# A change to a kernel

A Trainium2 kernel in Tile. Each change is traced through the code before it is run; then its result is given, and at the end why.

## The inputs

From the reference program:

~~~python
D_MODEL = 1024
BATCH = 1
SEQ = 512
DEPTH = 2
N_MIXERS = 2
N_SSM_LAYERS = (DEPTH + 1) // 2
N_ATTN_LAYERS = DEPTH // 2
N_SUB = 3
D_FF = 2816
SSM_EXPAND = 2
D_INNER = SSM_EXPAND * D_MODEL
SSM_HEADDIM = 64
SSM_HEADS = D_INNER // SSM_HEADDIM
SSM_GROUPS = 4
SSM_STATE = 128
CONV_WIDTH = 3
CHUNK = 128
CONV_CH = D_INNER + 2 * SSM_GROUPS * SSM_STATE
SSM_IN = D_INNER + CONV_CH + 2 * SSM_HEADS
DA_HEADS = 8
DA_HEAD_DIM = 64
DA_V_DIM = 2 * DA_HEAD_DIM
DA_QK = DA_HEADS * 2 * DA_HEAD_DIM
DA_QKV = 2 * DA_QK + DA_HEADS * DA_V_DIM
Q_BLOCK = 128
ALPHA = (2 * DEPTH) ** 0.25
BETA = (8 * DEPTH) ** -0.25
LN_EPS = 1e-5
kernel_name = "hybrid_ssd_diffattn_macaron_deepnorm_adaln"
_drawn_inputs = setup_inputs
def setup_inputs(seed: int = 0) -> dict:
    key = jax.random.key(seed)
    ks = jax.random.split(key, 24)
    f32 = jnp.float32
    nrm = lambda k, s, sc: jax.random.normal(k, s, f32) * sc
    NS, NA, H = N_SSM_LAYERS, N_ATTN_LAYERS, SSM_HEADS
    dt0 = jnp.exp(jax.random.uniform(ks[12], (NS, 2, H), f32) * (math.log(0.1) - math.log(0.001)) + math.log(0.001))
    return {
        "x": nrm(ks[0], (BATCH, SEQ, D_MODEL), 1.0),
        "c": nrm(ks[1], (BATCH, D_MODEL), 1.0),
        "ada_w": nrm(ks[2], (DEPTH, D_MODEL, N_SUB * 3 * D_MODEL), 0.1 * D_MODEL ** -0.5),
        "ada_b": nrm(ks[3], (DEPTH, N_SUB * 3 * D_MODEL), 0.01),
        "ln_g": 1.0 + nrm(ks[4], (DEPTH, N_SUB, D_MODEL), 0.01),
        "ln_b": nrm(ks[5], (DEPTH, N_SUB, D_MODEL), 0.01),
        "ffn_w_gate": nrm(ks[6], (DEPTH, 2, D_MODEL, D_FF), D_MODEL ** -0.5),
        "ffn_w_up": nrm(ks[7], (DEPTH, 2, D_MODEL, D_FF), D_MODEL ** -0.5),
        "ffn_w_down": nrm(ks[8], (DEPTH, 2, D_FF, D_MODEL), BETA * D_FF ** -0.5),
        "ssm_w_in": nrm(ks[9], (NS, D_MODEL, SSM_IN), D_MODEL ** -0.5),
        "ssm_conv_w": nrm(ks[10], (NS, CONV_WIDTH, CONV_CH), CONV_WIDTH ** -0.5),
        "ssm_conv_b": nrm(ks[11], (NS, CONV_CH), 0.01),
        "ssm_dt_bias": dt0 + jnp.log(-jnp.expm1(-dt0)),
        "ssm_a_log": jnp.log(jax.random.uniform(ks[13], (NS, 2, H), f32, 1.0, 16.0)),
        "ssm_d": 1.0 + nrm(ks[14], (NS, H), 0.01),
        "ssm_norm_g": 1.0 + nrm(ks[15], (NS, D_INNER), 0.01),
        "ssm_w_out": nrm(ks[16], (NS, D_INNER, D_MODEL), BETA * D_INNER ** -0.5),
        "attn_w_qkv": nrm(ks[17], (NA, D_MODEL, DA_QKV), D_MODEL ** -0.5),
        "attn_lambda": nrm(ks[18], (NA, 4, DA_HEAD_DIM), 0.1),
        "attn_subln_g": 1.0 + nrm(ks[19], (NA, DA_V_DIM), 0.01),
        "attn_w_out": nrm(ks[20], (NA, DA_HEADS * DA_V_DIM, D_MODEL), BETA * (DA_HEADS * DA_V_DIM) ** -0.5),
    }
def setup_inputs(seed=0):
    import zlib
    import numpy as np
    out = dict(_drawn_inputs(seed))
    spreads = {}
    factors = {'ada_b': 4.031, 'ssm_conv_b': 8.0, 'ssm_d': 8.0, 'ssm_norm_g': 8.0, 'attn_subln_g': 8.0}
    for name, (base, spread) in spreads.items():
        noise = np.random.default_rng([zlib.crc32(name.encode()), seed]).standard_normal(out[name].shape)
        drawn = base * np.exp(spread * noise) if base else spread * noise
        out[name] = __import__('jax').numpy.asarray(drawn.astype(out[name].dtype))
    for name, factor in factors.items():
        out[name] = (out[name] * factor).astype(out[name].dtype)
    return out
~~~

## The kernel

This version passes the check below. Parts that the changes do not touch are left out, as marked.

~~~python
import math
from contextlib import ExitStack
import numpy as np
import concourse.bass as bass
import concourse.tile as tile
from concourse import mybir
F32 = mybir.dt.float32
F32R = mybir.dt.float32r
AF = mybir.ActivationFunctionType
ALU = mybir.AluOpType
P = 128
T = 512
D = 1024
KT = D // P
FT = 22
FPARTS = (8, 7, 7)
NA = 32
NRW = 6
NG = 4
NREP = 16
NST = 128
ALPHA = 4.0 ** 0.25
EPS = 1e-5
LAM_INIT = 0.8 - 0.6 * math.exp(-0.3 * 1)
FULL = ((0, T),)
HALVES = ((0, T // 2), (T // 2, T))
H = T // 2
C_ADB = 0
C_LNG = 144
C_LNB = 192
C_CW = 240
C_CB = 312
C_NG = 336
C_SG = 352
C_D = 353
NPAR = 369
SYNC = mybir.DependencyInfo(mybir.DependencyClass.Sync, mybir.DependencyReason.DATA)
NOSYNC = mybir.DependencyInfo(mybir.DependencyClass.NoSync, mybir.DependencyReason.DATA)
def hybrid_trunk(tc, xT, cb, par, cst, adaw, wgu, wdn0, wdn1, wdn2, wdt, win, wso, wqk, wv, wao, dist_in, dtp, lam_in, out):
    nc = tc.nc
    ctx = ExitStack()
    wdn = (wdn0, wdn1, wdn2)
    cp = ctx.enter_context(tc.tile_pool(name="cp", bufs=1))
    ap = ctx.enter_context(tc.tile_pool(name="ap", bufs=NA))
    tp = ctx.enter_context(tc.tile_pool(name="tp", bufs=6))
    wp = ctx.enter_context(tc.tile_pool(name="wp", bufs=3))
    sp = ctx.enter_context(tc.tile_pool(name="sp", bufs=2))
    ps = ctx.enter_context(tc.tile_pool(name="ps", bufs=4, space=bass.MemoryType.PSUM))
    BANKS = {"acc": 4, "mid": 2, "ln": 2}
    def big(dt=F32, name="big"):
        return ap.tile([P, T], dt, tag="a", name=name)
    def tmp(name="tmp"):
        return tp.tile([P, T], F32, tag="t", name=name)
    def acc(tag="acc"):
        return ps.tile([P, T], F32, tag=tag, name=tag, bufs=BANKS[tag])
    cond = cp.tile([P, D], F32, name="cond")
    nc.sync.dma_start(cond, cb.broadcast_to([P, D]))
    nc.scalar.activation(cond, cond, AF.Silu)
    pars = cp.tile([P, NPAR], F32, name="pars")
    csts = cp.tile([P, 2, P], F32, name="csts")
    ident, ones = csts[:, 0, :], csts[:, 1, :]
    invd = cp.tile([P, 1], F32, name="invd")
    nc.gpsimd.memset(invd, 1.0 / D)
    invg = cp.tile([P, 1], F32, name="invg")
    nc.gpsimd.memset(invg, 1.0 / 512)
    inve = cp.tile([P, 1], F32, name="inve")
    nc.gpsimd.memset(inve, 1.0 / P)
    mhalf = cp.tile([P, 4], F32, name="mhalf")
    nc.gpsimd.memset(mhalf, -0.5)
    def pc(c, n=1):
        return pars[:, c : c + n]
    fifth, at = [None], [0]
    def load(src, n=1024):
        at[0] = (at[0] + 1) % 5
        if fifth[0] is not None and at[0] == 0:
            raw = fifth[0].tile([P, 1024], F32, tag="raw5", name="raw", bufs=1)
        else:
            raw = wp.tile([P, 1024], F32, tag="raw", name="raw", bufs=4)
        nc.sync.dma_start(raw[:, :n], src)
        return raw[:, :n]
# ... lines 81 to 84 left out
    def split(raw, where=None, home=None):
        n = raw.shape[-1]
        if where == "a":
            hi, lo = [], []
            for o in range(0, n, T):
                r = raw[:, o : o + T]
                h, l = big(F32R, "wah"), big(F32R, "wal")
                x = nc.scalar.activation(h, r, AF.Copy)
                y = nc.vector.tensor_tensor(out=l, in0=r, in1=h.bitcast(F32), op=ALU.subtract)
                for a, b in zip((x, y), behind):
                    tc.add_manual_dep(a.ins, b.ins.name, NOSYNC, reason="inputs before weights")
                hi.append(h)
                lo.append(l)
            return [(hi[c // T][:, c % T : c % T + P], lo[c // T][:, c % T : c % T + P]) for c in range(0, n, P)]
        hi, lo = ring(home)
        nc.scalar.activation(hi[:, :n], raw, AF.Copy)
        nc.vector.tensor_tensor(out=lo[:, :n], in0=raw, in1=hi[:, :n].bitcast(F32), op=ALU.subtract)
        return Unit(hi, lo, n)
    def ring(home=None):
        pool = home or wp
        if home is None and extra[0] is not None:
            turn[0] ^= 1
            pool = extra[0] if turn[0] else wp
        return pool.tile([P, 1024], F32R, tag="wh", name="wh"), pool.tile([P, 1024], F32R, tag="wl", name="wl")
    class Unit:
        def __init__(self, hi, lo, n):
            self.hi, self.lo, self.n = hi, lo, n
        def __getitem__(self, s):
            if isinstance(s, slice):
                return [self[k] for k in range(*s.indices(self.n // P))]
            return self.hi[:, s * P : (s + 1) * P], self.lo[:, s * P : (s + 1) * P]
        def cols(self, a, b):
            return self.hi[:, a:b], self.lo[:, a:b]
    def split_act(src, scale=None):
        hi, lo = big(F32R, "hi"), big(F32R, "lo")
        split_into(hi, lo, src, scale)
        return hi, lo
    def split_into(hi, lo, src, scale=None):
        if scale is None:
            x = nc.scalar.activation(hi, src, AF.Copy)
            y = nc.vector.tensor_tensor(out=lo, in0=src, in1=hi.bitcast(F32), op=ALU.subtract)
            return x, y
        else:
            nc.scalar.activation(hi, src, AF.Copy, scale=scale)
            nc.vector.scalar_tensor_tensor(
                out=lo, in0=src, scalar=scale, in1=hi.bitcast(F32), op0=ALU.mult, op1=ALU.subtract
            )
    last_mm, gate = [None], [None]
    def gated(x):
        if gate[0] is not None:
            tc.add_manual_dep(x.ins, gate[0].ins.name, NOSYNC, reason="behind a projection")
        return x
    def shut():
        gate[0] = last_mm[0]
    def mm3(o, terms, after=None, start=True):
        n, j, last = 3 * len(terms), 0, None
        for wh, wl, uh, ul in terms:
            for a, b in ((wh, uh), (wh, ul), (wl, uh)):
                last = nc.tensor.matmul(o, lhsT=a, rhs=b, start=start and j == 0, stop=j == n - 1, skip_group_check=not start)
                if j == 0 and after is not None:
                    tc.add_manual_dep(last.ins, after.ins.name, NOSYNC, reason="one accumulation group per bank")
                j += 1
        return last
    def proj(o, w, u, m=P, cols=FULL, prev=None):
        for a, b in cols:
            prev = mm3(
                o[:m, a:b], [(w[k][0], w[k][1], u[k][0][:, a:b], u[k][1][:, a:b]) for k in range(len(u))], prev
            )
        last_mm[0] = prev
        return prev
    mods = [cp.tile([P, 72], F32, name=f"mods{l}") for l in range(2)]
    def ada_unit(l, j):
        raw = load(adaw[l, j])
        nc.vector.scalar_tensor_tensor(
            out=raw, in0=raw, scalar=1.0, in1=cond, op0=ALU.mult, op1=ALU.mult,
            accum_out=mods[l][:, j : j + 1],
        )
    onep, shift, gvec, lnG, lnB, lnag, lnab = {}, {}, {}, {}, {}, {}, {}
    def vec(name):
        return cp.tile([P, KT], F32, name=name)
    def mod_cols(t, n, ty, add, d0=0, d1=KT):
        l, s = divmod(n, 3)
        j = s * 24 + ty * 8
        nc.vector.scalar_tensor_tensor(
            out=t[:, d0:d1], in0=mods[l][:, j + d0 : j + d1], scalar=add,
            in1=pc(C_ADB + l * 72 + j + d0, d1 - d0), op0=ALU.add, op1=ALU.add,
        )
        return t
    def make_shift_scale(n):
        shift[n] = mod_cols(vec(f"sh{n}"), n, 0, 0.0)
        onep[n] = mod_cols(vec(f"sc{n}"), n, 1, 1.0)
        m = n - 1
        g, b = pc(C_LNG + m * 8, KT), pc(C_LNB + m * 8, KT)
# ... lines 178 to 180 left out
        nc.vector.tensor_tensor(out=lnB[m], in0=onep[n], in1=b, op=ALU.mult)
        nc.vector.tensor_tensor(out=lnB[m], in0=lnB[m], in1=shift[n], op=ALU.add)
        lnag[m] = vec(f"lnag{m}")
        x = nc.vector.tensor_scalar(out=lnag[m], in0=g, scalar1=ALPHA, scalar2=None, op0=ALU.mult)
        lnab[m] = vec(f"lnab{m}")
        y = nc.vector.tensor_scalar(out=lnab[m], in0=b, scalar1=ALPHA, scalar2=None, op0=ALU.mult)
        for a in (x, y):
            tc.add_manual_dep(a.ins, first_ln[0].ins.name, NOSYNC, reason="not before the first inputs")
    def make_gate(n):
        gvec[n] = mod_cols(vec(f"gv{n}"), n, 2, 1.0)
        if n % 3 != 1:
            nc.vector.tensor_scalar(out=gvec[n], in0=gvec[n], scalar1=0.5, scalar2=None, op0=ALU.mult)
    def ada_stream(l, js):
        for j in js:
            ada_unit(l, j)
            if (j + 1) % 8 == 0:
                s, ty = divmod(j // 8, 3)
                n = l * 3 + s
                if ty == 1 and n > 0:
                    make_shift_scale(n)
                elif ty == 2:
                    make_gate(n)
            yield
    def advance(g, n):
        for _ in range(n):
            if g is None or next(g, "end") == "end":
                return
    def rstd(st, n):
        t = sp.tile([P, 4], F32, tag="rv", name="rv")
        nc.vector.tensor_scalar(out=t[:, :n], in0=st, scalar1=EPS, scalar2=None, op0=ALU.add)
        r = sp.tile([P, 4], F32, tag="rr", name="rr")
        nc.gpsimd.tensor_tensor(out=r[:, :n], in0=t[:, :n], in1=mhalf[:, :n], op=ALU.pow)
        return r
    def bcast_cols(o, cols):
        for j in range(cols.shape[-1]):
            gated(nc.tensor.transpose(o[:, j * P : (j + 1) * P], cols[:, j : j + 1].broadcast_to([P, P]), ident))
    resid = cp.tile([P, KT, T], F32, name="resid")
    res = [resid[:, d, :] for d in range(KT)]
    onesd = cp.tile([P, P], F32, name="onesd")
    nc.gpsimd.memset(onesd, 1.0 / D)
    onesn = cp.tile([P, P], F32R, name="onesn")
    nc.vector.tensor_scalar(out=onesn, in0=onesd, scalar1=float(D // P), scalar2=None, op0=ALU.mult)
    def two(x):
        return x.unsqueeze(1).broadcast_to([P, 2, x.shape[-1]])
    u_pairs = {}
    def u_tiles():
        pairs = [
            tuple(ap.tile([P, 2, T], F32R, tag="u", name=x, bufs=KT) for x in ("uh", "ul")) for _ in range(KT // 2)
        ]
        u = [tuple(x[:, e, :] for x in pairs[d // 2]) for d in range(KT) for e in (d % 2,)]
        u_pairs[id(u)] = pairs
        return u
    class LN:
        def __init__(self, n):
            self.n = n
            self.u = None
        def shift(self):
            pm = acc("ln")
            z0 = tp.tile([P, T], F32R, tag="t", name="z0")
            nc.scalar.activation(z0, res[0], AF.Copy)
            nc.tensor.matmul(pm, lhsT=onesn, rhs=z0, start=True, stop=True)
            m0 = ap.tile([P, T], F32, tag="l", name="m0", bufs=3)
            nc.scalar.activation(m0, pm, AF.Copy)
            for d in range(0, KT, 2):
                pair = resid[:, d : d + 2, :]
                nc.vector.tensor_tensor(out=pair, in0=pair, in1=two(m0), op=ALU.subtract)
                yield
        def feed(self, d, a, b):
            z = res[d][:, a:b]
            if d == 0:
                self.sc = ap.tile([P, T], F32, tag="l", name="sc", bufs=3)
                self.ss = ap.tile([P, T], F32, tag="l", name="ss", bufs=3)
                nc.scalar.activation(self.ss[:, a:b], z, AF.Square)
                return
            sq = sp.tile([P, T], F32, tag="sq", name="sq")
            nc.scalar.activation(sq[:, a:b], z, AF.Square)
            c0 = res[0] if d == 1 else self.sc
            nc.vector.tensor_tensor(out=self.sc[:, a:b], in0=c0[:, a:b], in1=z, op=ALU.add)
            nc.vector.tensor_tensor(out=self.ss[:, a:b], in0=self.ss[:, a:b], in1=sq[:, a:b], op=ALU.add)
        def stats(self, a, b):
            n, m = self.n, (b - a) // P
            st = acc("ln")
            mb = acc("mid")[:, : b - a]
            nc.tensor.matmul(mb, lhsT=onesd, rhs=self.sc[:, a:b], start=True, stop=True)
            for q, c0 in enumerate((self.sc, self.ss)):
                for j in range(m):
                    o = a + j * P
                    nc.tensor.matmul(
                        st[:, q * m + j : q * m + j + 1], lhsT=c0[:, o : o + P], rhs=invd, start=True, stop=True
                    )
            rb = acc("ln")[:, : b - a]
            sv = sp.tile([P, 4], F32, tag="sv", name="sv")
            nc.vector.tensor_copy(sv[:, :m], st[:, :m])
            vr = sp.tile([P, 4], F32, tag="vr", name="vr")
            nc.vector.scalar_tensor_tensor(
                out=vr[:, :m], in0=sv[:, :m], scalar=-1.0, in1=sv[:, :m], op0=ALU.mult, op1=ALU.mult
            )
            nc.vector.scalar_tensor_tensor(
                out=vr[:, :m], in0=st[:, m : 2 * m], scalar=EPS, in1=vr[:, :m], op0=ALU.add, op1=ALU.add
            )
            r = sp.tile([P, 4], F32, tag="rr", name="rr")
# ... lines 282 to 287 left out
        def normalize(self, a, b, rb):
# ... lines 289 to 305 left out
            for d in range(0, KT, 2):
# ... lines 307 to 309 left out
                for e in range(2):
                    G, B = lnG[n][:, d + e : d + e + 1], lnB[n][:, d + e : d + e + 1]
# ... lines 312 to 320 left out
        def residual(self):
            n = self.n
            def mk(d):
                return lambda: nc.scalar.activation(
                    res[d], res[d], AF.Identity, bias=lnab[n][:, d : d + 1], scale=lnag[n][:, d : d + 1]
                )
            later.extend(mk(d) for d in range(KT) if n < 5)
    later = []
    def scale_residual(k=KT):
        for f in later[:k]:
            f()
        del later[:k]
    def add_res(d, pd, n, a, b):
        nc.vector.scalar_tensor_tensor(
            out=res[d][:, a:b], in0=pd[:, a:b], scalar=gvec[n][:, d : d + 1], in1=res[d][:, a:b],
            op0=ALU.mult, op1=ALU.add,
        )
    next_u = [None]
    def first_units(n):
        if n == 1:
            src = [win[e] for e in range(2)]
        elif n == 4:
            src = [wqk[0, e] for e in range(2)]
        else:
            src = [wgu[{2: 1, 3: 2, 5: 3}[n], j // 2, j % 2] for j in range(3)]
        return [split(load(x), "a") for x in src]
    def down_units(n, u, units, ln=None, KEEP=4):
        last = ln is not None
        keep = []
        for ld in units:
            for d, w in ld():
                if last and d >= KT - KEEP:
                    keep.append((d, w))
                    continue
                pd = acc()
                proj(pd, w, u)
                add_res(d, pd, n, 0, T)
                if last:
                    ln.feed(d, 0, T)
            yield
        if last:
            finish(n, ln, [(d, w, u) for d, w in keep])
    def finish(n, ln, keep, begun={}):
        norm = None
        for a, b in HALVES:
            for d, w, u in keep:
                if a == 0 and d in begun:
                    pd, k0 = begun[d]
                    last_mm[0] = mm3(pd[:, a:b], [(*w[k], *(x[:, a:b] for x in u[k])) for k in range(k0, len(u))], start=False)
                else:
                    pd = acc()
                    proj(pd, w, u, cols=((a, b),))
                add_res(d, pd, n, a, b)
                ln.feed(d, a, b)
                advance(norm, 2)
            advance(norm, KT)
            norm = ln.normalize(a, b, ln.stats(a, b))
        advance(norm, KT)
        next_u[0] = ln.u
        ln.residual()
    def merged_units(n, ln, old, wo, wn, home):
        half = len(old)
        for q in range(2):
            w = split(load(wo[q]))
            for e in range(2):
                pd, d = acc(), 2 * q + e
                proj(pd, w[e * 4 : e * 4 + 4], old)
                add_res(d, pd, n, 0, T)
                if d == 0:
                    shifting = ln.shift()
                advance(shifting, 1)
                yield
        w0 = {2: split(load(wo[2]), home=home[0])}
        begun = {}
        for e in range(2):
            pd = acc("mid")
            proj(pd, w0[2][e * 4 : e * 4 + 4], old, cols=HALVES[:1])
            begun[4 + e] = (pd, half)
            yield
        new = yield
        for q in range(2):
            w = split(load(wn[q]))
            for e in range(2):
                pd, d = acc(), 2 * q + e
                proj(pd, w[e * 4 : e * 4 + 4], new)
                add_res(d, pd, n, 0, T)
                ln.feed(d, 0, T)
        keep = []
        for q in range(2, 4):
            w1 = split(load(wn[q]), home=home[q - 1])
            if q == 3:
                w0[3] = split(load(wo[3]), home=home[3])
            for e in range(2):
                c = slice(e * 4, e * 4 + 4)
                keep.append((2 * q + e, w0[q][c] + w1[c], old + new))
        finish(n, ln, keep, begun)
    def send(g, x):
        try:
            g.send(x)
        except StopIteration:
            pass
    def input_forms(u):
        for k in range(4):
# ... lines 424 to 432 left out
            def half(x, j):
                return tuple(y[:, j * H : (j + 1) * H] for y in x)
# ... lines 435 to 438 left out
    def weight_forms(g, u):
        h = T
        direct, s75, s63 = ring(), ring(), ring()
        one = tuple(extra[0].tile([P, T], F32R, tag=x, name=x, bufs=2) for x in ("w4h", "w4l"))
        def parts(x, r):
            nc.scalar.activation(x[0], r, AF.Copy)
            nc.vector.tensor_tensor(out=x[1], in0=r, in1=x[0].bitcast(F32), op=ALU.subtract)
# ... lines 446 to 454 left out
        def blocks(x, j):
            return [(x[0][:, c : c + P], x[1][:, c : c + P]) for c in range(j * h, (j + 1) * h, P)]
# ... lines 457 to 460 left out
    def seven(raw_g, raw_u, forms, hs):
        w = weight_forms(raw_g, raw_u)
        def product(j, o, **kw):
            return mm3(o, [(*w[j][k], *forms[k][j]) for k in range(4)], **kw)
        A, B, C = acc(), acc(), acc("mid")
# ... lines 466 to 486 left out
    def ffn(n, stream=None, per=(0, 0, 0), pre=None, first7=FT):
        forms, making = [], None
        ln, shifting = LN(n), None
        sc = ExitStack()
        extra[0] = fifth[0] = sc.enter_context(tc.tile_pool(name=f"wx{n}", bufs=3))
        idx = {0: 0, 2: 1, 3: 2, 5: 3}[n]
        u = next_u[0]
        f = 0
        pre = pre or first_units(n)
        for pi, nf in enumerate(FPARTS):
            hs = []
            open7 = None
            for _ in range(nf):
                if f >= first7:
                    g = seven(load(wgu[idx, f, 0]), load(wgu[idx, f, 1]), forms, hs)
                    next(g)
                    advance(shifting, 1)
                    if open7 is not None:
                        next(open7, None)
                    next(g)
                    open7 = g
                    f += 1
                    continue
                wg, wu = (pre.pop(0) if pre else split(load(wgu[idx, f, e])) for e in range(2))
                cols = HALVES if f < 2 and n > 0 else FULL
                tag = "mid" if f == 2 else "ln" if f == 3 and n == 0 else "acc"
                pg = acc(tag)
                proj(pg, wg, u, cols=cols)
# ... lines 515 to 521 left out
                if first7 - 4 <= f < first7:
                    making = making or input_forms(u)
                    forms.append(next(making))
                f += 1
                scale_residual(2 if f < 5 else KT)
                if f > 3 or n > 0:
                    advance(stream, per[0])
            if open7 is not None:
                next(open7, None)
            def mk(d):
                return lambda: [(d, split(load(wdn[pi][idx, d], nf * P)))]
            for _ in down_units(n, hs, [mk(d) for d in range(KT)], ln if pi == len(FPARTS) - 1 else None):
                advance(stream, per[1 if pi < 2 else 2])
            if pi == len(FPARTS) - 2:
                shifting = ln.shift()
        extra[0] = fifth[0] = None
        sc.close()
    def wide_units(w):
        def mk(q):
            def ld():
                s = split(load(w[q]))
                return [(q * 2 + e, s[e * 4 : e * 4 + 4]) for e in range(2)]
            return ld
        return [mk(q) for q in range(4)]
    def ssm(n):
        u = next_u[0]
        sc = ExitStack()
        ep = sc.enter_context(tc.tile_pool(name="ep", bufs=2))
        dp = sc.enter_context(tc.tile_pool(name="dp", bufs=1, space=bass.MemoryType.DRAM))
        masks = big(name="masks")
        nc.sync.dma_start(masks, cst[:, 2 * P :])
        sgt, sle, sge, slt = (masks[:, j * P : (j + 1) * P] for j in range(4))
        dtc = big(name="dtc")
        nc.sync.dma_start(dtc, dtp)
        W = 256
        bias = ep.tile([P, 4, 64], F32, name="ssbias", bufs=1)
        dd = ep.tile([P, 4, 32], F32, name="dd", bufs=1)
        scr = dp.tile([NREP, 32, 3, T], F32, name="scr")
        def dt_proj():
            w = split(load(wdt, 512))
            pd = acc("mid")
            wk = [(w.hi[:, k * 64 : (k + 1) * 64], w.lo[:, k * 64 : (k + 1) * 64]) for k in range(KT)]
            proj(pd, wk, u, m=64, cols=HALVES)
            return pd
        def dt_chain(pd):
            dtT = tmp("dtT")
            nc.scalar.activation(dtT[:64], pd[:64], AF.Copy)
            pt = acc("ln")
            for i in range(4):
                nc.tensor.transpose(pt[:, i * 64 : (i + 1) * 64], dtT[:64, i * P : (i + 1) * P], ident[:64, :64])
            e12, e3 = (ep.tile([P, 2, T], F32, tag="rw", name="ew", bufs=NRW) for _ in range(2))
            e1, e2, e3 = e12[:, 0, :], e12[:, 1, :], e3[:, 0, :]
            v, q, e, uu, lu = e1[:, :W], e1[:, W:], e2[:, :W], e2[:, W:], e3[:, :W]
            nc.vector.tensor_tensor(out=v, in0=pt[:, :W], in1=dtc[:, :W], op=ALU.add)
            nc.vector.scalar_tensor_tensor(out=q, in0=v, scalar=-1.0, in1=v, op0=ALU.mult, op1=ALU.max)
            nc.scalar.activation(e, q, AF.Exp, scale=-1.0)
            ea = e3[:, W:]
            nc.scalar.activation(ea, dtc[:, W:], AF.Exp)
            nc.vector.tensor_scalar(out=v, in0=v, scalar1=0.0, scalar2=None, op0=ALU.max)
            nc.vector.tensor_scalar(out=uu, in0=e, scalar1=1.0, scalar2=None, op0=ALU.add)
            nc.scalar.activation(lu, uu, AF.Ln)
            nc.vector.tensor_scalar(out=uu, in0=uu, scalar1=1.0, scalar2=None, op0=ALU.subtract)
            nc.vector.tensor_tensor(out=uu, in0=e, in1=uu, op=ALU.subtract)
            nc.vector.tensor_scalar(out=e, in0=e, scalar1=-0.5, scalar2=1.0, op0=ALU.mult, op1=ALU.add)
            nc.vector.tensor_tensor(out=uu, in0=uu, in1=e, op=ALU.mult)
            nc.vector.tensor_tensor(out=lu, in0=lu, in1=uu, op=ALU.add)
            nc.vector.tensor_tensor(out=v, in0=v, in1=lu, op=ALU.add)
            at = q
            nc.vector.scalar_tensor_tensor(out=at, in0=v, scalar=-1.0, in1=ea, op0=ALU.mult, op1=ALU.mult)
            nc.vector.tensor_scalar(out=v, in0=v, scalar1=1e-37, scalar2=None, op0=ALU.max)
            nc.scalar.activation(lu, v, AF.Ln)
            pcs = acc("ln")
            nones = tmp("nones")[:, :P]
            nc.gpsimd.memset(nones, -1.0)
            plan = {
                (0, 0): [(sgt, 0), (nones, 1)], (0, 1): [(sgt, 1)],
                (0, 2): [(sle, 2)], (0, 3): [(ones, 2), (sle, 3)],
                (1, 0): [(sge, 0), (ones, 1)], (1, 1): [(sge, 1)],
                (1, 2): [(slt, 2)], (1, 3): [(nones, 2), (slt, 3)],
            }
            for (dr, i), lst in plan.items():
                for k, (mk, j) in enumerate(lst):
                    nc.tensor.matmul(
                        pcs[:, i * 64 + dr * 32 : i * 64 + dr * 32 + 32], lhsT=mk,
                        rhs=at[:, j * 64 + dr * 32 : j * 64 + dr * 32 + 32],
                        start=k == 0, stop=k == len(lst) - 1,
                    )
            cs = tmp("cs")[:, :W]
            nc.scalar.activation(cs, pcs[:, :W], AF.Copy)
            nc.vector.tensor_tensor(out=bias.rearrange("p i h -> p (i h)"), in0=lu, in1=cs, op=ALU.subtract)
            pr = acc("ln")
            for i in range(4):
                nc.tensor.transpose(pr[:64, i * P : (i + 1) * P], cs[:, i * 64 : (i + 1) * 64], ident)
            rows = big(name="rows")
            nc.scalar.activation(rows[:64], pr[:64], AF.Copy)
            rowe = big(name="rowe")
            nc.scalar.activation(rowe[32:64, :W], pr[32:64, :W], AF.Exp)
            nc.scalar.activation(rowe[0:32, W:], pr[0:32, W:], AF.Exp)
            nc.scalar.activation(dd[:, 0:2, :], bias[:, 0:2, 0:32], AF.Exp)
            nc.scalar.activation(dd[:, 2:4, :], bias[:, 2:4, 32:64], AF.Exp)
            for j, a, b, src in ((0, 0, T, rows[0:32]), (1, 0, T, rows[32:64]), (2, 0, W, rowe[32:64]), (2, W, T, rowe[0:32])):
                nc.sync.dma_start(
                    scr[:, :, j, a:b].rearrange("r h x -> h r x"), src[:, a:b].unsqueeze(1).broadcast_to([32, NREP, b - a])
                )
        last_in, last_exp = [None], [None]
        def conv(w, ct, cols=FULL):
            pp = acc()
            proj(pp, w, u, cols=cols)
            x = big(name="xc")
            first = nc.scalar.activation(x, pp, AF.Identity, bias=pc(C_CB + ct), scale=pc(C_CW + 24 + ct))
            if last_exp[0] is not None:
                tc.add_manual_dep(first.ins, last_exp[0].ins.name, NOSYNC, reason="decay matrices first")
# ... lines 634 to 640 left out
        def zproj(w):
            pz = acc()
            proj(pz, w, u)
            z = big(name="z")
            last_in[0] = nc.vector.tensor_copy(z, pz)
            return z
        def units_bc(g, dst, cols=FULL, pre=None):
            def mk(e):
                return lambda: dst.append(conv(pre[e] if pre else split(load(win[g * 10 + e])), 16 + 4 * e + g, cols))
            return [mk(e) for e in range(2)]
        def units_x(g, dst, cols=FULL):
            def mk(e):
                return lambda: dst.append(conv(split(load(win[g * 10 + 2 + e])), g * 4 + e, cols))
            return [mk(e) for e in range(4)]
        def units_z(g, dst):
            def mk(e):
                return lambda: dst.append(zproj(split(load(win[g * 10 + 6 + e]))))
            return [mk(e) for e in range(4)]
        def silu(ts):
            for t in ts:
                s = nc.scalar.activation(t, t, AF.Silu)
                tc.add_manual_dep(s.ins, last_in[0].ins.name, SYNC, reason="SiLUs together")
        def prepare(g, xs, bc):
            Bt, Ct = bc
            pb = acc("ln")
            for i in range(4):
                nc.tensor.transpose(pb[:, i * P : (i + 1) * P], Bt[:, i * P : (i + 1) * P], ident)
            bt = big(name="bt")
            nc.scalar.activation(bt, pb, AF.Copy)
            xt, cbs, states = [], [], []
            for c in range(2):
                pp = acc("ln")
                for o in range(2):
                    i = 2 * c + o
                    nc.tensor.matmul(
                        pp[:, o * W : (o + 1) * W], lhsT=Bt[:, i * P : (i + 1) * P], rhs=Ct[:, c * W : (c + 1) * W],
                        start=True, stop=True,
                    )
                cb_ = big(name="cb")
                nc.scalar.activation(cb_, pp, AF.Copy)
                cbs.append(cb_)
            for c in range(2):
                pst = acc("ln")
                for o in range(2):
                    i = 2 * c + o
                    pp = acc("ln")
                    for k in range(4):
                        nc.tensor.transpose(pp[:, k * P : (k + 1) * P], xs[k][:, i * P : (i + 1) * P], ident)
                    x = big(name="xt")
                    nc.scalar.activation(x, pp, AF.Copy)
                    xt.append(x)
                    xd = tmp("xd")
                    nc.vector.tensor_tensor(
                        out=xd.rearrange("p (h e) -> p h e", h=8), in0=x.rearrange("p (h e) -> p h e", h=8),
                        in1=dd[:, i, g * 8 : (g + 1) * 8].unsqueeze(2).broadcast_to([P, 8, 64]), op=ALU.mult,
                    )
                    nc.tensor.matmul(pst, lhsT=bt[:, i * P : (i + 1) * P], rhs=xd, start=o == 0, stop=o == 1)
                st = big(name="st")
                nc.scalar.activation(st, pst, AF.Copy)
                states.append(st)
            return xt, cbs, states, Ct
        rows_of = {}
        def fetch(ft):
            if ft >= 16:
                return
            for h in (2 * ft, 2 * ft + 1):
                rw = ep.tile([P, 2, T], F32, tag="rw", name="rw", bufs=NRW)
                nc.sync.dma_start(rw, scr[:, h].unsqueeze(1)[:, :, 0:2].broadcast_to([NREP, P // NREP, 2, T]))
                rows_of[h] = rw
        def ssd_head(h, Ct):
            rw = rows_of.pop(h)
            ch = ep.tile([P, T], F32, tag="ch", name="ch", bufs=3)
            nc.sync.dma_start(ch, scr[:, h].unsqueeze(1)[:, :, 2].broadcast_to([NREP, P // NREP, T]))
            nc.vector.tensor_tensor(out=ch, in0=ch, in1=Ct, op=ALU.mult)
            dx = ep.tile([P, 2, 2, P], F32, tag="dx", name="dx")
            f4 = rw[:, 0, :].rearrange("p (c o q) -> p c o q", c=2, o=2)
            b4 = rw[:, 1, :].rearrange("p (c o q) -> p c o q", c=2, o=2)
            for o, i_, fwd in (
                (f4[:, :, 0, :], f4[:, :, 0, :], True), (b4[:, :, 1, :], b4[:, :, 1, :], False),
            ):
                mask(o, i_, fwd)
            for o in range(2):
                mask(dx[:, :, o, :], (b4 if o == 0 else f4)[:, :, o, :], o == 1, inplace=False)
            return rw, ch, dx
        def mask(o, i_, fwd, inplace=True):
            sg = 1 if fwd else -1
            nc.gpsimd.affine_select(
                out=o, in_=i_, pattern=[[0, 2], [sg, P]], compare_op=ALU.is_ge,
                fill=-1.0e30, base=0, channel_multiplier=-sg,
            )
        def ssd_mats(h, c, rw, dx, cbs):
            i, cc = 2 * c, slice(c * W, (c + 1) * W)
            nc.scalar.activation(rw[:, 0, cc], rw[:, 0, cc], AF.Exp, bias=bias[:, i, h : h + 1])
            nc.scalar.activation(rw[:, 1, cc], rw[:, 1, cc], AF.Exp, bias=bias[:, i + 1, 32 + h : 33 + h])
            nc.scalar.activation(dx[:, c, 0, :], dx[:, c, 0, :], AF.Exp, bias=bias[:, i, 32 + h : 33 + h])
            e = nc.scalar.activation(dx[:, c, 1, :], dx[:, c, 1, :], AF.Exp, bias=bias[:, i + 1, h : h + 1])
            last_exp[0] = e if h < 24 else None
            dg = rw.rearrange("p d (k q) -> p (d k) q", k=4)[:, i : i + 6 : 5, :]
            nc.gpsimd.tensor_tensor(out=dg, in0=dg, in1=dx[:, c], op=ALU.add)
            E = rw[:, :, cc]
            nc.vector.tensor_tensor(out=E, in0=E, in1=cbs[c].rearrange("p (k q) -> p k q", k=2), op=ALU.mult)
        def ssd_out(pr_, c, heads, py, xt, states):
            col = [slice(pr_ * P + hh * 64, pr_ * P + (hh + 1) * 64) for hh in range(2)]
            cc = slice(c * W, (c + 1) * W)
            for k in range(3):
                for hh in range(2):
                    rw, ch, _ = heads[hh]
                    lhs = xt[2 * c + k][:, col[hh]] if k < 2 else states[1 - c][:, col[hh]]
                    rhs = rw[:, k, cc] if k < 2 else ch[:, cc]
                    nc.tensor.matmul(py[hh * 64 : (hh + 1) * 64, cc], lhsT=lhs, rhs=rhs, start=k == 0, stop=k == 2)
        def gated_norm(g, ys, zs):
            ss = big(name="gss")
            for k in range(4):
                nc.vector.tensor_tensor(out=ys[k], in0=ys[k], in1=zs[k], op=ALU.mult)
                if k == 0:
                    nc.scalar.activation(ss, ys[k], AF.Square)
                else:
                    sq = tmp("sq")
                    nc.scalar.activation(sq, ys[k], AF.Square)
                    nc.vector.tensor_tensor(out=ss, in0=ss, in1=sq, op=ALU.add)
            st = acc("ln")
            for i in range(4):
                nc.tensor.matmul(st[:, i : i + 1], lhsT=ss[:, i * P : (i + 1) * P], rhs=invg, start=True, stop=True)
            r = rstd(st[:, :4], 4)
            def rest():
                rb = acc("ln")
                bcast_cols(rb, r[:, :4])
                yr = []
                for k in range(4):
                    o = tmp("yn")
                    nc.vector.scalar_tensor_tensor(
                        out=o, in0=ys[k], scalar=pc(C_NG + g * 4 + k), in1=rb, op0=ALU.mult, op1=ALU.mult
                    )
                    yr.append(split_act(o))
                return yr
            return rest
        def run(units):
            for f in units:
                f()
        pre = first_units(n)
        pd = dt_proj()
        bc, xs, zs = [], [], [[] for _ in range(NG)]
        run(units_bc(0, bc, cols=HALVES, pre=pre))
        run(units_x(0, xs, cols=HALVES)[:2])
        dt_chain(pd)
        run(units_x(0, xs)[2:])
        fetch(0)
        silu(bc + xs)
        scale_residual()
        run(units_z(0, zs[0])[:2])
        cur = prepare(0, xs, bc)
        outs, yrs = {}, {}
        ln, shifting = LN(n), []
        norm = None
        def outp(gg):
            if gg not in outs:
                outs[gg] = down_units(n, yrs[gg], wide_units(wso[gg]))
                if gg == NG - 2:
                    shifting.append(ln.shift())
            next(outs[gg])
            if shifting:
                advance(shifting[0], 2)
        for g in range(NG):
            xt, cbs, states, Ct = cur
            nbc, nxs = [], []
            first = units_z(g, zs[g])[len(zs[g]) :]
            if g < NG - 1:
                first = units_bc(g + 1, nbc) + units_x(g + 1, nxs) + first
            todo = first + ([lambda gg=g - 1: outp(gg)] * 4 if g > 0 else [])
            tot, done, batched = len(todo), 0, False
            for s in range(8):
                pr_, c = divmod(s, 2)
                ft = g * 4 + pr_
                if c == 0:
                    fetch(ft + 1)
                    heads = [ssd_head(ft * 2 + hh, Ct) for hh in range(2)]
                    py = acc("mid")
                for hh in range(2):
                    ssd_mats(ft * 2 + hh, c, heads[hh][0], heads[hh][2], cbs)
                ssd_out(pr_, c, heads, py, xt, states)
                if c == 1:
                    nc.vector.scalar_tensor_tensor(
                        out=xs[pr_], in0=xs[pr_], scalar=pc(C_D + ft), in1=py, op0=ALU.mult, op1=ALU.add
                    )
                if s == 0 and norm is not None:
                    rest = norm()
                if s == 2 and norm is not None:
                    yrs[g - 1] = rest()
                while done < tot - (2 if g == NG - 1 else 0) and done < (s + 1) * tot // 8:
                    todo[done]()
                    done += 1
                if done >= len(first) and not batched and (s >= 6 or done == tot):
                    batched = True
                    silu(zs[g] + nbc + nxs)
                    if g < NG - 1:
                        cur = prepare(g + 1, nxs, nbc)
            norm = (lambda g=g, xs=xs: gated_norm(g, xs, zs[g]))
            xs = nxs
        yr = norm()()
        run(todo[done:])
        advance(shifting[0], 4)
        for _ in down_units(n, yr, wide_units(wso[NG - 1]), ln, 6):
            pass
        sc.close()
    def attention(n):
        u = next_u[0]
        sc = ExitStack()
        bp = fifth[0] = sc.enter_context(tc.tile_pool(name="bp", bufs=1))
        dist = bp.tile([P, 896], F32, name="dist")
        nc.sync.dma_start(dist, dist_in)
        l4 = bp.tile([P, 8], F32, name="l4")
        lt = tmp("lam")
        nc.sync.dma_start(lt[:, :256], lam_in)
        for j in range(2):
            nc.vector.scalar_tensor_tensor(
                out=lt[:, 256:320], in0=lt[:, 128 * j : 128 * j + 64], scalar=1.0, in1=lt[:, 128 * j + 64 : 128 * j + 128],
                op0=ALU.mult, op1=ALU.mult, accum_out=l4[:, j : j + 1],
            )
        nc.scalar.activation(l4[:, 2:4], l4[:, 0:2], AF.Exp)
        nc.vector.tensor_tensor(out=l4[:, 4:5], in0=l4[:, 3:4], in1=l4[:, 2:3], op=ALU.subtract)
        nc.vector.tensor_scalar(out=l4[:, 5:6], in0=l4[:, 4:5], scalar1=-LAM_INIT, scalar2=None, op0=ALU.add)
        nlam = l4[:, 5:6]
        nc.vector.tensor_scalar(out=l4[:, 6:7], in0=pc(C_SG), scalar1=1.0 - LAM_INIT, scalar2=None, op0=ALU.mult)
        subg = l4[:, 6:7]
        qks, V = {}, {}
        def unit_qk(h, e, cols=FULL, pre=None):
            def f():
                pp = acc()
                proj(pp, pre or split(load(wqk[h, e])), u, cols=cols)
                qks[h, e] = []
                for m in range(2):
                    r, o = (slice(j * 64, j * 64 + 64) for j in (m, 1 - m))
                    if e == 1:
# ... lines 874 to 876 left out
                        qks[h, e].append(k)
                    else:
                        hi, lo = big(F32R, "qh"), big(F32R, "ql")
                        split_into(hi[r], lo[r], pp[r], 0.125)
# ... lines 881 to 900 left out
        def score_step(h, i, bt):
            sm = sp.tile([P, 8], F32, tag="sm", name="sm", bufs=4)
            ss, pt = [acc("mid") for _ in range(2)], []
            c = slice(i * P, (i + 1) * P)
            for m in range(2):
                for j, q in enumerate(qks[h, 0][m]):
                    nc.tensor.matmul(ss[m], lhsT=q[:, c], rhs=qks[h, 1][m], start=j == 0, stop=j == 1)
            for m in range(2):
                p = tmp("p")
                nc.vector.tensor_tensor_reduce(
                    out=p, in0=ss[m], in1=bt[:, 384 - i * P : 896 - i * P], scale=1.0, scalar=-3.0e38,
                    op0=ALU.add, op1=ALU.max, accum_out=sm[:, m : m + 1],
                )
# ... lines 914 to 924 left out
        def turn_step(i, w, wh, wl):
            pw = acc("ln")
            for k in range(4):
                gated(nc.tensor.transpose(pw[:, k * P : (k + 1) * P], w[:, k * P : (k + 1) * P], ident))
            pw3 = pw.rearrange("p (k t) -> p k t", k=4)
            split_into(wh[:, :, i * P : (i + 1) * P], wl[:, :, i * P : (i + 1) * P], pw3)
        def values(h, wh, wl, fill=None):
            terms = []
            for k in range(4):
# ... lines 934 to 936 left out
            po = acc("ln")
            mm3(po, terms, gate[0])
            o, sq = tmp("o"), tmp("sq")
            nc.scalar.activation(sq, po, AF.Square)
            nc.scalar.activation(o, po, AF.Copy)
            if fill:
                fill()
            st = acc("ln")
            for i in range(4):
                gated(nc.tensor.matmul(st[:, i : i + 1], lhsT=sq[:, i * P : (i + 1) * P], rhs=inve, start=True, stop=True))
            r = rstd(st[:, :4], 4)
            def rest():
                if fill:
                    fill()
                rb = acc("ln")
                bcast_cols(rb, r[:, :4])
                nc.vector.scalar_tensor_tensor(out=o, in0=o, scalar=subg, in1=rb, op0=ALU.mult, op1=ALU.mult)
                os_[h] = split_act(o)
# ... lines 955 to 962 left out
        for h in range(8):
            bt = bp.tile([P, 896], F32, tag="bt", name="bt")
            nc.scalar.activation(bt, dist, AF.Copy, scale=-(2.0 ** -(h + 1)))
            wh = bp.tile([P, 4, T], F32R, tag="wth", name="wth")
            wl = bp.tile([P, 4, T], F32R, tag="wtl", name="wtl")
            todo = []
            if h < 7:
                todo += [unit_qk(h + 1, e) for e in range(2)]
            if h in (1, 3, 5):
                todo.append(unit_v((h + 1) // 2))
            for i in range(4):
                w = score_step(h, i, bt)
                back.append(lambda i=i, w=w, wh=wh, wl=wl: turn_step(i, w, wh, wl))
                if i == 3:
                    back.append(lambda h=h, wh=wh, wl=wl: values(h, wh, wl, fill if h == 7 else None))
                    back.append(lambda: rests.pop(0)())
                if h == 7 and i == 2:
                    end = merged_units(n, LN(n), [os_[k] for k in range(4)], wao[0], wao[1], (bp, None, None, None))
                if todo:
                    todo.pop(0)()
                while len(back) > 2 and not (h == 7 and i == 3):
                    back.pop(0)()
        def fill(k=1):
            for _ in range(k):
                next(end)
            shut()
        for f in back[:-3]:
            f()
        fill(3)
        back[-3]()
        fill(1)
        back[-2]()
        back[-1]()
        gate[0] = None
        next(end)
        send(end, [os_[h] for h in range(4, 8)])
        fifth[0] = None
        sc.close()
    shift[0], onep[0] = vec("sh0"), vec("sc0")
    up, ks = u_tiles(), []
    for d in range(KT):
# ... lines 1004 to 1007 left out
        nc.sync.dma_start(res[d], xT[:, d, :])
        mod_cols(shift[0], 0, 0, 0.0, d, d + 1)
        mod_cols(onep[0], 0, 1, 1.0, d, d + 1)
        uf = tmp("uf")
        hl = up[d]
        for o in (hl[0], uf):
            x = nc.scalar.activation(o, res[d], AF.Identity, bias=shift[0][:, d : d + 1], scale=onep[0][:, d : d + 1])
        y = nc.vector.tensor_tensor(out=hl[1], in0=uf, in1=hl[0].bitcast(F32), op=ALU.subtract)
        behind[:] = (x, y) if d else (x,)
        first_ln[0] = y
        later.append(lambda d=d: nc.scalar.activation(res[d], res[d], AF.Copy, scale=ALPHA))
        ks.append(split(load(wgu[0, d // 2, d % 2]), "a" if d < 6 else None))
        behind.clear()
    nc.sync.dma_start(csts, cst[:, : 2 * P].rearrange("p (j q) -> p j q", j=2))
# ... lines 1022 to 1024 left out
    ffn(0, st0, (2, 2, 1), [[k[j] for k in ks] for j in range(8)], first7=10)
    advance(st0, 100)
    ssm(1)
    st1 = ada_stream(1, range(72))
    ffn(2, st1, (1, 2, 0), first7=4)
    ffn(3, st1, (1, 2, 0), first7=4)
    advance(st1, 100)
    attention(4)
    ffn(5, first7=4)
    ctx.close()
_NAMES = ["xT", "cb", "par", "cst", "adaw", "wgu", "wdn0", "wdn1", "wdn2", "wdt", "win", "wso", "wqk", "wv", "wao", "dist", "dtp", "lam"]
def _layout(i):
    f = {k: np.asarray(v) for k, v in i.items()}
    A = {}
    cc = np.ascontiguousarray
    def cols(v, n):
        return cc(np.reshape(v, (n, P)).T)
    def rows(v):
        v = np.reshape(v, (1, -1))
        return np.broadcast_to(v, (P, v.shape[1]))
    def unit(w):
        k, nn = w.shape
        return w.reshape(k // P, P, nn // P, P).transpose(2, 1, 0, 3)
# ... lines 1048 to 1059 left out
    A["dtp"] = cc(np.concatenate(
        [rows(np.tile(f[k][0].reshape(-1), 4)) for k in ("ssm_dt_bias", "ssm_a_log")], axis=1
# ... lines 1062 to 1073 left out
        gu.append(np.stack([g, u], axis=1).reshape(FT, 2, P, 1024))
# ... lines 1075 to 1087 left out
    order = []
    for g in range(NG):
        order += [32 + g, 36 + g] + [16 + 4 * g + j for j in range(4)] + [4 * g + j for j in range(4)]
    b = b[order]
    A["win"] = cc(b.reshape(40, P, 1024))
    def wide(w, parts):
        k = w.shape[0] // parts
        r = []
        for p_ in range(parts):
            b = unit(w[p_ * k : (p_ + 1) * k])
            r.append(b.reshape(4, 2, P, 512).transpose(0, 2, 1, 3).reshape(4, P, 1024))
        return cc(np.stack(r))
    A["wso"] = wide(f["ssm_w_out"][0], 4)
    w = f["attn_w_qkv"][0]
    q, k = unit(w[:, :1024]), unit(w[:, 1024:2048])
# ... lines 1103 to 1106 left out
def kernel(**inputs):
    import concourse.bacc as bacc
    from concourse.bass_utils import run_bass_kernel_spmd
    A = _layout(inputs)
    nc = bacc.Bacc("TRN2", target_bir_lowering=False, num_devices=1, dynamic_dma_scratch_size=2048)
    aps = {k: nc.dram_tensor(f"in_{k}", A[k].shape, F32, kind="ExternalInput").ap() for k in _NAMES}
    out = nc.dram_tensor("out_0", (D, T), F32, kind="ExternalOutput").ap()
    with tile.TileContext(nc) as tc:
        hybrid_trunk(tc, *[aps[k] for k in _NAMES], out)
    r = run_bass_kernel_spmd(nc, [{f"in_{k}": A[k] for k in _NAMES}], core_ids=[0])
    o = r.results[0]["out_0"]
    return np.ascontiguousarray(np.asarray(o).reshape(D, T).T).reshape(1, T, D)
~~~

## The check

Each version is built for the chip and then run in the instruction-level simulator with its race detector on. The run must end, and the outputs must be finite and agree with the reference within bounds. A version can fail by a data race, a semaphore race, a deadlock, NaN or inf, wrong values, a read of memory that it has not written, or a refusal by the build. The simulator fills memory that was never written with NaN and refuses most reads of bytes that still belong to an earlier tile. Tile gives a tile its slot at its first write; tiles of one tag take their slots in the order in which the code first writes them, while other ready work may be reordered; a deadlock over slots is found when the kernel is built. The race detector takes semaphore waits and drains, with what follows from them, as order. Queue order serves between TensorE's matmuls and transposes, except in the row-tile case below; on another engine it does not order a compute instruction's write after an earlier compute instruction's read, whatever the distance. It also counts as data races, when nothing orders them, two engines on one PSUM bank and 32-partition quadrant, reads included; two matmuls from different row tiles of one tiling mode into one bank and quadrant; and two Pool instructions in which different Q7 cores both read or both write the same 16 partitions, the cores being counted from each operand's start partition. A wait on an engine's compute instruction covers its earlier compute instructions. Most reads of SBUF or PSUM bytes last written under another tensor's name are refused, padding included.

## Change 1, to the kernel above

~~~diff
--- before.py
+++ after.py
@@ -378,7 +378,7 @@
         advance(norm, KT)
         next_u[0] = ln.u
         ln.residual()
-    def merged_units(n, ln, old, wo, wn, home):
+    def merged_units(n, ln, old, wo, wn, home, shifting=None):
         half = len(old)
         for q in range(2):
             w = split(load(wo[q]))
@@ -386,8 +386,7 @@
                 pd, d = acc(), 2 * q + e
                 proj(pd, w[e * 4 : e * 4 + 4], old)
                 add_res(d, pd, n, 0, T)
-                if d == 0:
-                    shifting = ln.shift()
+                shifting = shifting or ln.shift()
                 advance(shifting, 1)
                 yield
         w0 = {2: split(load(wo[2]), home=home[0])}
@@ -546,7 +545,8 @@
     def ssm(n):
         u = next_u[0]
         sc = ExitStack()
-        ep = sc.enter_context(tc.tile_pool(name="ep", bufs=2))
+        es = ExitStack()
+        ep = es.enter_context(tc.tile_pool(name="ep", bufs=2))
         dp = sc.enter_context(tc.tile_pool(name="dp", bufs=1, space=bass.MemoryType.DRAM))
         masks = big(name="masks")
         nc.sync.dma_start(masks, cst[:, 2 * P :])
@@ -748,7 +748,7 @@
                     lhs = xt[2 * c + k][:, col[hh]] if k < 2 else states[1 - c][:, col[hh]]
                     rhs = rw[:, k, cc] if k < 2 else ch[:, cc]
                     nc.tensor.matmul(py[hh * 64 : (hh + 1) * 64, cc], lhsT=lhs, rhs=rhs, start=k == 0, stop=k == 2)
-        def gated_norm(g, ys, zs):
+        def gated_norm(g, ys, zs, fill=None):
             ss = big(name="gss")
             for k in range(4):
                 nc.vector.tensor_tensor(out=ys[k], in0=ys[k], in1=zs[k], op=ALU.mult)
@@ -758,11 +758,15 @@
                     sq = tmp("sq")
                     nc.scalar.activation(sq, ys[k], AF.Square)
                     nc.vector.tensor_tensor(out=ss, in0=ss, in1=sq, op=ALU.add)
+            if fill:
+                fill(2)
             st = acc("ln")
             for i in range(4):
-                nc.tensor.matmul(st[:, i : i + 1], lhsT=ss[:, i * P : (i + 1) * P], rhs=invg, start=True, stop=True)
+                gated(nc.tensor.matmul(st[:, i : i + 1], lhsT=ss[:, i * P : (i + 1) * P], rhs=invg, start=True, stop=True))
             r = rstd(st[:, :4], 4)
             def rest():
+                if fill:
+                    fill(1)
                 rb = acc("ln")
                 bcast_cols(rb, r[:, :4])
                 yr = []
@@ -780,33 +784,31 @@
         pre = first_units(n)
         pd = dt_proj()
         bc, xs, zs = [], [], [[] for _ in range(NG)]
+        fetch(0)
         run(units_bc(0, bc, cols=HALVES, pre=pre))
         run(units_x(0, xs, cols=HALVES)[:2])
         dt_chain(pd)
         run(units_x(0, xs)[2:])
-        fetch(0)
         silu(bc + xs)
         scale_residual()
         run(units_z(0, zs[0])[:2])
         cur = prepare(0, xs, bc)
         outs, yrs = {}, {}
-        ln, shifting = LN(n), []
+        ln = LN(n)
+        shifting = ln.shift()
         norm = None
         def outp(gg):
             if gg not in outs:
                 outs[gg] = down_units(n, yrs[gg], wide_units(wso[gg]))
-                if gg == NG - 2:
-                    shifting.append(ln.shift())
             next(outs[gg])
-            if shifting:
-                advance(shifting[0], 2)
         for g in range(NG):
             xt, cbs, states, Ct = cur
             nbc, nxs = [], []
             first = units_z(g, zs[g])[len(zs[g]) :]
             if g < NG - 1:
                 first = units_bc(g + 1, nbc) + units_x(g + 1, nxs) + first
-            todo = first + ([lambda gg=g - 1: outp(gg)] * 4 if g > 0 else [])
+            late = lambda gg, k: [lambda: outp(gg)] * k
+            todo = first + (late(0, 4) if g == 1 else late(1, 2) if g > 1 else [])
             tot, done, batched = len(todo), 0, False
             for s in range(8):
                 pr_, c = divmod(s, 2)
@@ -826,21 +828,30 @@
                     rest = norm()
                 if s == 2 and norm is not None:
                     yrs[g - 1] = rest()
-                while done < tot - (2 if g == NG - 1 else 0) and done < (s + 1) * tot // 8:
+                while done < (s + 1) * tot // 8:
                     todo[done]()
                     done += 1
+                if g == NG - 1 and s > 2:
+                    advance(shifting, 1)
                 if done >= len(first) and not batched and (s >= 6 or done == tot):
                     batched = True
                     silu(zs[g] + nbc + nxs)
                     if g < NG - 1:
                         cur = prepare(g + 1, nxs, nbc)
-            norm = (lambda g=g, xs=xs: gated_norm(g, xs, zs[g]))
+            norm = (lambda fill=None, g=g, xs=xs: gated_norm(g, xs, zs[g], fill))
             xs = nxs
-        yr = norm()()
-        run(todo[done:])
-        advance(shifting[0], 4)
-        for _ in down_units(n, yr, wide_units(wso[NG - 1]), ln, 6):
-            pass
+        es.close()
+        wy = sc.enter_context(tc.tile_pool(name="wy", bufs=3))
+        tail = merged_units(n, ln, yrs[NG - 2], wso[NG - 2], wso[NG - 1], (wy, wy, None, wy), shifting)
+        def fill(k):
+            for _ in range(k):
+                next(tail)
+            shut()
+        yr = norm(fill)()
+        gate[0] = None
+        for _ in range(4):
+            next(tail)
+        send(tail, yr)
         sc.close()
     def attention(n):
         u = next_u[0]
~~~

### Trace

1. Hunks in order.
- `merged_units` gains `shifting=None` and creates the shift only when none is passed in.
- In `ssm`, pool `ep` moves to its own stack `es`; `dp` and its DRAM tile `scr` stay on `sc`.
- `gated_norm` gains `fill`; its statistics matmuls and broadcasts come behind a gate.
- `fetch(0)` moves above `units_bc`, the x units and `dt_chain`. It touches tag "rw" (6 buffers) and DRAM tile `scr`.
- `shifting` becomes one generator made early, and `outp` no longer creates or advances it.
- `late` spreads `outp(0)` and `outp(1)`; `outp(2)` disappears.
- The loop advances `shifting` for g = 3, s > 2.
- The tail closes `es`, opens `wy` (tags "wh" and "wl", 3 buffers), and runs `merged_units` on groups 2 and 3.

2. `merged_units` from attention: the call there passes six arguments, so `shifting` is None. At q = 0, e = 0, after `add_res(0, ...)`, `shifting or ln.shift()` makes the generator; later trips keep it, since a generator object is true. That is the same sequence as under `if d == 0`. Closed.

3. Yield count in the new tail. `merged_units` yields 4 times in the first loop and 2 times in the `begun` loop, then stops at `new = yield`. `gated_norm` calls `fill(2)`, `rest` calls `fill(1)`, and the tail then runs four `next(tail)`: 2 + 1 + 4 = 7. The seventh stops at `new = yield`, and `send(tail, yr)` delivers the list there. `yrs[NG - 2]` is the 4-entry list set at g = 3, s = 2, so `half` is 4 and `w[e * 4 : e * 4 + 4]` matches it. Closed.

4. Units of `outp`. For g = 1: `first` has 2 + 4 + 4 = 10 units (zs[1] empty), plus four calls, 14 in all. At s = 2 the list runs to 42 // 8 = 5, so no call comes before `yrs[0] = rest()`. For g = 2: 10 + 2 calls, index 10 reached at s = 7 (96 // 8 = 12), after `yrs[1]`. For g = 3: 4 z units + 2 calls, at s = 6 (42 // 8 = 5) and s = 7 (6). Group 1 gets 2 + 2 of its 4 units. Groups 2 and 3 go to the tail. Every output weight group is used once.

5. Shift. At g = 3 the advances come at s = 3, 4, 5, 6, 7. The generator yields after each of four pairs, so s = 6 finishes the pairs and s = 7 exhausts it. Each pair loses the same per-token `m0`, and `add_res` only adds, so the order against `add_res` does not change the normalized result. `ln.feed` first runs in the tail. With the exhausted generator passed in, `advance(shifting, 1)` returns at once. Closed.

6. Does `fetch(0)` still read written bytes? The moved call stands as
`fetch(0)` / `run(units_bc(0, ...))` / `run(units_x(0, ...)[:2])` / `dt_chain(pd)`.
The body of `fetch` is printed. With ft = 0 it passes `if ft >= 16`, then for h = 0 and 1 takes `rw` and issues at once
`nc.sync.dma_start(rw, scr[:, h].unsqueeze(1)[:, :, 0:2].broadcast_to(...))`.
It is a direct call, not a deferred lambda.

7. Who writes `scr`? It is made by `scr = dp.tile([NREP, 32, 3, T], F32, name="scr")`, with no fill. The only writes printed are the four DMAs that end `dt_chain`, in the loop over `(0, 0, T, rows[0:32])`, `(1, 0, T, rows[32:64])` and the two `rowe` parts, into `scr[:, :, j, a:b]`. They need `rows` or `rowe`, which need `pr`, `cs`, `pcs` and so most of `dt_chain`. `dt_proj()`, which runs earlier, only computes `pd`. The omitted part of `conv` runs after `fetch(0)` in code order, and `ssd_head` runs later still, so neither can supply the bytes beforehand.

8. Can Tile turn the order around? Dependencies are recorded as instructions are traced. At the trace of `fetch(0)` no write of `scr` exists, so no read-after-write edge can be made. The later writes with j = 0 and 1 see an earlier read and become write-after-read: they must come after it. The tracked order therefore fixes the reading DMA ahead of the data. No second fetch repairs it: in the group loop the calls are `fetch(ft + 1)`, giving 1 to 15 and a void 16, and `rows_of.pop(h)` for h = 0 and 1 takes the tiles filled by `fetch(0)`.

9. What is read: for each of heads 0 and 1, 16 replicas of 2 × 512 fp32, never written. The first write of `scr` comes after the read, so the access has either no slot or NaN-filled bytes. Were it let through, `affine_select` would keep NaN on the retained side of the mask and `ssd_mats` would put it through Exp and into the matmuls of `ssd_out`. The read itself comes before any of that.

10. Tag "rw": `fetch(0)` takes 2 slots, then `e12` and `e3` of `dt_chain` take 2 more, 4 of 6, so the moved fetch causes no slot wait. Closed.

11. Tag "a" in g = 3: `yrs[1]` 8, `yrs[2]` 8, xs 4, xt 4, `cbs` 2, states 2, Ct 1, and zs up to 4, which sums to 33 against NA = 32 when the fourth z is written at s = 5. Is that a cycle? The two remaining `outp(1)` calls free `yrs[1]`, and they need `yrs[1]`, weights, and "acc" banks, of which pz holds one of 4. They do not read the fourth z, so as ready work they can be scheduled ahead of its write. This gives a stall, not a proven cycle.

12. Tail pools: `ep` held rw 24 KiB, ch 6, dx 4, `ssbias` 1 and dd 0.5; `wy` takes 3 × 2 × 4 KiB = 24 KiB in their place. `home[2]` is None, so that split uses `wp`. The "mid" banks: the two `begun` tiles are consumed in the first half, before `stats` asks for its own. In `merged_units` the second half of d = 4, 5 uses `acc()`. `es` closing before `dp` concerns different memories. Closed on the printed lines.

13. Weighing: the read in steps 6 to 9 is certain on every schedule, because dependency tracking itself places it before the only writers. The slot pressure of step 11 is only possible. The forecast is that the change fails with a read of never-written memory: `fetch(0)` reading `scr` before `dt_chain`. NaN downstream would be only its later consequence.

Verdict before the run: it reads memory that it has not written, or goes out of bounds (chance of passing: 2 in 100).

### Result

The version produced NaN or inf.

~~~text
NonfiniteError: scr_3721 has 131072 nan elements, 100%
~~~

## Trying a fix

Steps 6 to 9 found it: `scr_3721` is `scr`, and 131072 is one `fetch` DMA's 16 × 8 × 2 × 512 elements, all NaN. A repair must put `fetch(0)` after the writes of `scr` that it reads; among the calls of `ssm`, directly after `dt_chain(pd)` is the earliest legal place.

~~~diff
--- before.py
+++ after.py
@@ -785,8 +785,8 @@
         pd = dt_proj()
         bc, xs, zs = [], [], [[] for _ in range(NG)]
-        fetch(0)
         run(units_bc(0, bc, cols=HALVES, pre=pre))
         run(units_x(0, xs, cols=HALVES)[:2])
         dt_chain(pd)
+        fetch(0)
         run(units_x(0, xs)[2:])
         silu(bc + xs)
~~~

All four writes of `scr` are now traced before the two reads, so each read waits for them. Tag "rw" holds `e12`, `e3` and two fetched tiles, 4 of 6 slots. The failing version reached the simulator, so its pools and slots did build, although the moved fetch gives the scheduler a new order. The remaining risk is a fault in the new tail that the early NaN hid; its yields, banks and weight groups count out, so a pass is likely. Chance of passing: 88 in 100.

The patched version passed the check.

The run confirms that the later `fetch(0)` cures the fault and that the new tail agrees with the reference, though the patched version was not run on a chip. No run tested another hunk alone. The forecast's "each read waits for them" is too wide: the reads take `0:2`, so they need the two writes with j = 0 and 1, not the `rowe` pair. The patch gives up fetching ahead of `units_bc` and `dt_chain`, but keeps the fetch ahead of the last two x units.

## Why change 1 failed

The deciding rule is that a read sees only bytes written before it, and that unwritten bytes are NaN in the simulator. It comes from the check's description; the missing write comes from the code. Before the change the call came after `dt_chain(pd)`, so the reads depended on the writes. The code shows that a chip would be harmed (not run): heads 0 and 1 would take whatever the DRAM held as their decay rows, and no later fetch refills them.

The trace in hindsight. The forecast named the right read, but the check reported it as NaN, which step 13 expected only downstream. Steps 6 to 8 decided it and hold. Step 9 left two ways open, "either no slot or NaN-filled bytes"; the message settles NaN, met at `scr` itself, so the path through `affine_select` and `ssd_mats` was not reached. Step 11's sum of 33 against `NA = 32` recounts; the patched version has the same tiles there and builds, which settles that it is no deadlock. Step 7 rests on the order of calls where `conv` is partly left out; `ssd_head` is printed whole and does not write `scr`.

To carry over. When a change moves a prefetch earlier, find the writes of the bytes it reads and check that the code traces those writes before the moved call; otherwise Tile can order the writes only after the read.
